# A change to a kernel

A Trainium2 kernel in raw Bass. Each change is traced through the code before it is run; then its result is given, and at the end why.

## The inputs

From the reference program:

~~~python
D_MODEL = 1024
BATCH = 1
SEQ = 512
DEPTH = 1
HEAD_DIM = 64
ATTN_SCALE = HEAD_DIM ** -0.5
SWA_Q_HEADS = 8
SWA_KV_HEADS = 2
SWA_GROUP = SWA_Q_HEADS // SWA_KV_HEADS
SWA_WINDOW = 128
SWA_BLOCK = 128
MOBA_HEADS = 8
MOBA_BLOCK = 256
MOBA_TOPK = 3
MOBA_Q_CHUNK = 32
NUM_BUCKETS = 32
MAX_EXACT = NUM_BUCKETS // 2
MAX_DISTANCE = 2048
N_ATTN_HEADS = SWA_Q_HEADS + MOBA_HEADS
SWA_Q_W = SWA_Q_HEADS * HEAD_DIM
SWA_KV_W = SWA_KV_HEADS * HEAD_DIM
MOBA_W = MOBA_HEADS * HEAD_DIM
N_BRANCHES = 2
IN_WIDTHS = (SWA_Q_W, SWA_KV_W, SWA_KV_W, MOBA_W, MOBA_W, MOBA_W, D_MODEL, D_MODEL)
IN_TOTAL = SWA_Q_W + 2 * SWA_KV_W + 3 * MOBA_W + N_BRANCHES * D_MODEL
D_FF = 4 * D_MODEL
N_MOD = 6
RMS_EPS = 1e-6
DEPTH_2 = 2
N_EVEN = (DEPTH_2 + 1) // 2
N_ODD = DEPTH_2 // 2
MIX_W = D_MODEL
A_WIDTH = MIX_W // 2
A_GROUPS = 8
A_GDIM = A_WIDTH // A_GROUPS
CHUNK = 128
B_WIDTH = MIX_W // 2
B_HEADS = 8
B_HDIM = B_WIDTH // B_HEADS
QBLOCK = 128
C_HEADS = 4
C_V = MIX_W // C_HEADS
def setup_inputs(seed=0):
    out = dict(first_inputs(seed))
    for name, value in second_inputs(seed + 1).items():
        if name != "x":
            out[name + "_2"] = value
    return out
def setup_inputs(seed=0):
    import zlib
    import numpy as np
    out = dict(_drawn_inputs(seed))
    spreads = {}
    factors = {'norm1_g': 7.591,
     'norm2_g': 2.879,
     'attn_sinks': 64.0,
     'sg_ln_g_2': 4.029,
     'sg_ln_b_2': 8.0,
     'sb_q_norm_g_2': 6.675,
     'sb_k_norm_g_2': 6.704,
     'od_conv_b_2': 8.0,
     'od_i_b_2': 64.0,
     'od_out_norm_g_2': 3.662}
    for name, (base, spread) in spreads.items():
        noise = np.random.default_rng([zlib.crc32(name.encode()), seed]).standard_normal(out[name].shape)
        drawn = base * np.exp(spread * noise) if base else spread * noise
        out[name] = jnp.asarray(drawn.astype(out[name].dtype))
    for name, factor in factors.items():
        out[name] = (out[name] * factor).astype(out[name].dtype)
    return out
~~~

## The kernel

This version passes the check below. Parts that the changes do not touch are left out, as marked.

~~~python
import itertools
from contextlib import ExitStack
import numpy as np
import concourse.bass as bass
from concourse import mybir
P = 128
S = 512
KT = 8
F32 = mybir.dt.float32
F32R = mybir.dt.float32r
ALU = mybir.AluOpType
ACT = mybir.ActivationFunctionType
AX = mybir.AxisListType.X
NEG = -1.0e30
EPS = 1e-6
NRAW = 4
NHL = 3
ARENA_N = 16800
COLS = {}
_at = 0
for _name, _n in (("ada_b", 48), ("norm1", 8), ("norm2", 8), ("final", 8), ("mix0", 8), ("mix1", 8),
                  ("mlp0", 8), ("mlp1", 8), ("sinks", 8), ("qn", 1), ("kn", 1), ("convw", 32), ("convb", 8),
                  ("ong", 8), ("ib", 1), ("fb", 1)):
    COLS[_name] = (_at, _at + _n)
    _at += _n
NPAR = _at
CC = {"ident": (0, 128), "ones": (128, 256), "bd": (256, 384), "U": (384, 512), "tri": (512, 640),
# ... lines 28 to 43 stand in the diff
            out += [(tag + "i", 8 * b + n) for n in range(8)] + [(tag + "o", 8 * b + n) for n in range(8)]
        return out
    plan += mlp("m0")
    plan += [("eq", 0), ("ek", 0)] + [("evg", c) for c in range(4)] + [("ev", c) for c in range(4)]
    plan += [(t, n) for n in (1, 2, 3) for t in ("eq", "ek")]
    plan += [("eu", n) for n in range(4)]
    plan += [("ewo", n) for n in range(8)]
    plan += mlp("m1")
    plan += [("og8", 0)] + [("oqk", n) for n in (0, 4, 1, 5, 2, 6, 3, 7)] + [("ov", c) for c in range(8)]
    plan += [("oo", n) for n in range(8)]
    plan += [("owo", n) for n in range(8)]
    plan += mlp("m2")
    return plan
PLAN = chunk_plan()
AT = {key: i for i, key in enumerate(PLAN)}
SPLITS = [key for key in PLAN if key[0] != "ada"]
NO = {key: n for n, key in enumerate(SPLITS)}
ADAS = [key for key in PLAN if key[0] == "ada"]
# ... lines 62 to 72 stand in the diff
PIECES = [(0, 512), (512, 1024), (1024, 1280)]
NORM = (0, 1, 2, 4, 5, 6)
RS = (0, 2, 4, 12, 14, 16)
BRING = {0: 1, 2: 2, 3: 3, 4: 4, 5: 5}
MLP = {"m0": 0, "m1": 32, "m2": 64}
RES = {"wo": 0, "ewo": 8, "owo": 16}
FOLD = {"m0": 0, "ewo": 8, "m1": 16, "owo": 24}
class Sems(dict):
    def __init__(self, make):
        self.make = make
# ... lines 83 to 92 stand in the diff
        def sb(name, shape, dt=F32):
            return ctx.enter_context(nc.sbuf_tensor(name, shape, dt))
        sem = Sems(lambda name: ctx.enter_context(nc.semaphore(name)))
        A, B = [[sb(f"R{b}{p}", [P, KT, S], F32R) for p in "hl"] for b in range(2)]
        WH = sb("WH", [P, NHL, 1024], F32R)
        WL = sb("WL", [P, NHL, 1024], F32R)
        RAW = sb("RAW", [P, NRAW, 1024])
        XT = sb("XT", [P, KT, S])
# ... lines 101 to 104 left out
        TMP = sb("TMP", [P, 4, S])
# ... lines 106 to 109 left out
        PSB = [ctx.enter_context(nc.psum_tensor(f"ps{i}", [P, S], F32)) for i in range(8)]
        def ps(b, lo=0, hi=S):
            return PSB[b][:, lo:hi]
        def pc(name, j=0):
            return par[:, COLS[name][0] + j:COLS[name][0] + j + 1]
# ... lines 115 to 118 left out
        def blocks(ap, n):
            return ap.rearrange("p (a b) -> p a b", a=n)
# ... lines 121 to 124 left out
        class Arena:
            def __init__(self):
                self.at = 0
            def take(self, *shape):
                n = 1
                for d in shape:
                    n *= d
                v = ARENA[:, self.at:self.at + n]
                self.at += n
                assert self.at <= ARENA_N, self.at
                if len(shape) == 2:
                    v = v.rearrange("p (a b) -> p a b", b=shape[1])
                return v
        ones1, ident = cc("ones")[:, 0:1], cc("ident")
        xs, xn = (ARENA[:, o:o + 4096].rearrange("p (a b) -> p a b", b=S) for o in (2560, 9216))
        nrs = NS[:, 7, 0:4]
        ar = Arena()
# ... lines 142 to 148 stand in the diff
        ar = Arena()
        QE, KE, VE, MX, VG = ar.take(4, S), ar.take(4, S), ar.take(4, S), ar.take(4, S), ar.take(4, S)
        LG, LB = CSB[:, 0:512], CSB[:, 512:1024]
        SQ2 = CSB[:, 0:512]
        SW, SBT, st, HN = ar.take(8, 128), ar.take(4, 128), ar.take(4, 16), ar.take(64)
        Z01, SP0, TS = ar.take(2, 1280), ar.take(1280), ar.take(384)
# ... lines 155 to 157 left out
        ar = Arena()
# ... lines 159 to 164 left out
        ar.at = at0
# ... lines 166 to 168 left out
        def rev(q, n):
            v = TR[:, q, 0:n]
            return bass.AP(v.tensor, v.offset + n - 1, [v.ap[0], [-1, n]])
        def mod_col(j):
            return mod[:, j:j + 1]
        def sync(e):
# ... lines 175 to 177 left out
            for i in range(len(PLAN)):
                r = i % NRAW
                if i >= NRAW:
                    before = PLAN[i - NRAW]
                    if before[0] == "ada":
                        e.wait_ge(sem["ada"], ADA_NO[before] + 1)
# ... lines 184 to 186 left out
            for k in range(KT):
                e.wait_ge(sem["mlp_x"], MLP["m2"] + 25 + k)
                e.dma_start(OUT[:, S * k:S * k + S], XT[:, k, :]).then_inc(sem["d_out"], 16)
            e.wait_ge(sem["d_out"], 16 * KT)
        free = {}
        def tensor(e):
            def open_bank(b):
                for name, v in free.pop(b, ()):
                    e.wait_ge(sem[name], v)
# ... lines 196 to 199 left out
            def gemm(jobs, x, ready=None, mid=None, mid_at=5):
                for k in range(KT):
                    if k == mid_at and mid is not None:
                        mid()
                    for key, b, after in jobs:
                        n = NO[key]
                        s = n % NHL
                        if k == 0:
                            e.wait_ge(sem["w_lo"], n + 1)
                            open_bank(b)
                        if ready is not None:
                            e.wait_ge(sem[ready(k)[0]], ready(k)[1])
                        w = slice(128 * k, 128 * k + 128)
                        t = three(b, WH[:, s, w], WL[:, s, w], x[0][:, k, :], x[1][:, k, :], k == 0, k == KT - 1)
                        if k == KT - 1:
                            t.then_inc(sem["mm"])
                for key, b, after in jobs:
                    free[b] = (after,)
# ... lines 218 to 265 left out
            def first_projections():
# ... lines 267 to 270 left out
                for n, (lo, hi) in enumerate(((0, 512), (512, 640))):
                    e.matmul(PSB[2 + n][0:16, 0:hi - lo], rbt[0:32, :], oh[0:32, lo:hi],
                             start=True, stop=True).then_inc(sem["vb_ps"])
                    free[2 + n] = (("vb_sb", n + 1),)
                gemm([(("ka", 0), 0, ("qkv", 5))], A)
                gemm([(("va", 0), 1, ("qkv", 6))], A)
                for c in range(4):
                    vgemm_part("vb", 0, c, A, (2, 3, 4, 5), ("tok", 0))
                e.wait_ge(sem["qkv"], 6)
                for tt in range(4):
# ... lines 281 to 391 stand in the diff
                for n in range(8):
                    i = NO["br", n]
                    s = i % NHL
                    e.wait_ge(sem["w_lo"], i + 1)
                    for half in range(2):
                        b = WIDE[(2 * n + half) % 4]
                        open_bank(b)
                        for k in range(4 * half, 4 * half + 4):
                            if n == 0:
                                e.wait_ge(sem["o_lo"], k + 1)
                            w = slice(128 * k, 128 * k + 128)
                            t = three(b, WH[:, s, w], WL[:, s, w], B[0][:, k, :], B[1][:, k, :], k % 4 == 0, k % 4 == 3)
                        t.then_inc(sem["mm" if half else "br_a"])
# ... lines 405 to 457 left out
            def head_apply(c):
                e.wait_ge(sem["hn"], 3 * c + 3)
                for m, b in ((2 * c, 3), (2 * c + 1, 7)):
                    open_bank(b)
                    for tt in range(4):
                        for r0 in (0, 64):
                            at = 8 * m + 2 * tt + r0 // 64
# ... lines 465 to 468 left out
            def spatial():
                e.wait_ge(sem["sw"], 1)
                for gp in range(4):
                    b = WIDE[(2 + gp) % 4]
                    open_bank(b)
                    for tt in range(4):
                        e.wait_ge(sem["ln2"], 4 * tt + 4)
                        for g in (2 * gp, 2 * gp + 1):
                            r0 = 64 * (g % 2)
# ... lines 478 to 481 left out
            def st_a(h):
                c, r0 = h // 2, 64 * (h % 2)
                e.wait_ge(sem["qkn"], 2 * c + 2)
                parts = [[(i, 128 * i, 128 * i + 128, 128 * i) for i in range(4)],
# ... lines 486 to 511 left out
            def st_c(h):
                r0 = 64 * (h % 2)
# ... lines 514 to 566 left out
            def ml_a(h):
                e.wait_ge(sem["silu"], 2 * h + 2)
                for i in range(4):
                    b, c0 = (2, 3, 6, 6)[i], (0, 0, 64, 320)[i]
# ... lines 571 to 609 left out
            def odd():
# ... lines 611 to 627 left out
                for h, b in enumerate((2, 3, 7, 6)):
                    open_bank(b)
                    at = CC["sel"][0] + 128 * h
# ... lines 631 to 663 left out
        def scalar(e):
            his = iter(range(len(SPLITS)))
            def hi(times=1):
                for n in itertools.islice(his, times):
                    i = AT[SPLITS[n]]
                    e.wait_ge(sem[f"raw{i % NRAW}"], 16 * (i // NRAW + 1))
                    if n >= NHL:
                        e.wait_ge(sem["mm"], n - NHL + 1)
                    e.activation(WH[:, n % NHL, :], RAW[:, i % NRAW, :], ACT.Copy).then_inc(sem["w_hi"])
# ... lines 673 to 679 left out
            def bring(i):
                e.wait_ge(sem["spr"], NORM[i] + 1)
                e.activation(SQ[:], ps(7), ACT.Copy).then_inc(sem["rb"])
            def square(i, k, x_done):
                e.wait_ge(sem[x_done[0]], x_done[1])
                if k == 0:
                    e.activation(SQ[:], XT[:, 0, :], ACT.Square).then_inc(sem["sq"])
# ... lines 687 to 689 left out
                e.activation(TMP[:, k % 4, :], XT[:, k, :], ACT.Square).then_inc(sem["sq"])
            def fold(k, g, x_done):
                e.wait_ge(sem[x_done[0]], x_done[1])
                e.activation(B[0][:, k, :], XT[:, k, :], ACT.Identity, scale=g).then_inc(sem["fhi"])
            def start():
                e.dma_start(CSB[:], bass.AP(CV.tensor, CV.offset, [[0, P], [1, 1024]])).then_inc(sem["d_c"], 16)
# ... lines 696 to 699 left out
                for k in range(KT):
                    e.wait_ge(sem[f"d_x{k - k % 2}"], 16)
                    e.activation(xs[:, k, :], XT[:, k, :], ACT.Square).then_inc(sem["sq"])
# ... lines 703 to 705 left out
                for k in range(KT):
# ... lines 707 to 713 left out
                    e.activation(A[0][:, k, :], TMP[:, k % 4, :], ACT.Copy).then_inc(sem["h1_hi"])
                hi(3)
            def keep(key, dst, b, done):
                e.wait_ge(sem["mm"], NO[key] + 1)
                e.activation(dst, ps(b), ACT.Copy).then_inc(sem[done])
            def first_projections():
# ... lines 720 to 724 left out
                keep(("va", 0), TMP[:, 0, :], 1, "qkv")
                hi(4)
                for tt in range(4):
                    if tt < 3:
                        e.wait_ge(sem["vmm"], tt + 1)
                    else:
                        e.wait_ge(sem["mm"], NO["vb", 3] + 1)
# ... lines 732 to 752 stand in the diff
            def gate_b(n, weights=False):
                keep_b = n % 2 if n < 2 else WIDE[n % 4]
                e.wait_ge(sem["mm"], NO["gb", n] + 1)
                e.activation(GB[:, n, :], ps(keep_b), ACT.Sigmoid).then_inc(sem["gb"])
                if weights:
# ... lines 758 to 789 stand in the diff
            def merge():
                for n in range(8):
                    hi()
                    e.wait_ge(sem["mrg"], 3 * n + 3)
                    e.activation(A[0][:, n, :], TMP[:, 2 * n % 4, :], ACT.Copy).then_inc(sem["br_hi"])
                for k in range(8):
                    square(1, k, ("res_x", RES["wo"] + k + 1))
                    if k:
                        hi(2 if k == 1 else 1)
            def norm2():
                sqrt(NS[:, 1, 0:4], RS[1] + 1)
                for k in range(KT):
# ... lines 802 to 806 left out
                    else:
# ... lines 808 to 810 left out
                        e.activation(B[0][:, k, :], TMP[:, j, :], ACT.Copy).then_inc(sem["h2_hi"])
            def mlp(tag, norm, then=None):
                base = MLP[tag]
                for blk in range(4):
                    for n in range(8):
                        i = 8 * blk + n
                        j, b = i % 4, WIDE[(16 * blk + n) % 4]
                        if norm is None:
# ... lines 819 to 823 left out
                            e.activation(A[0][:, n, :], TMP[:, j, :], ACT.Copy).then_inc(sem["mlp_hi"])
                            if i:
                                hi(2 if i == 1 else 1)
                        else:
# ... lines 828 to 836 left out
                            e.activation(A[0][:, n, :], TMP[:, j, :], ACT.Copy).then_inc(sem["mlp_hi"])
# ... lines 838 to 1072 left out
        def vector(e):
            los, adas = iter(range(len(SPLITS))), iter(ADAS)
            def lo(times=1):
                for n in itertools.islice(los, times):
                    i, s = AT[SPLITS[n]], n % NHL
                    e.wait_ge(sem["w_hi"], n + 1)
                    e.tensor_tensor(WL[:, s, :], RAW[:, i % NRAW, :], r32(WH[:, s, :]),
                                    ALU.subtract).then_inc(sem["w_lo"])
            def ada():
                key = next(adas)
                i, j = AT[key], key[1]
                r, c0 = i % NRAW, COLS["ada_b"][0] + j
                e.wait_ge(sem[f"raw{r}"], 16 * (i // NRAW + 1))
                e.tensor_tensor_reduce(RAW[:, r, :], RAW[:, r, :], CSB[:], 1.0, par[:, c0:c0 + 1], ALU.mult, ALU.add,
                                       mod_col(j)).then_inc(sem["ada"])
            def scale_shift(k):
                ada()
                ada()
                e.wait_ge(sem["ada"], 2 * k + 2)
                e.scalar_tensor_tensor(gs[:, 8 + k:9 + k], mod_col(8 + k), 1.0, pc("norm1", k), ALU.add,
                                       ALU.mult).then_inc(sem["g1"])
            def mean_eps(i, n):
                e.wait_ge(sem["ss"], NORM[i] + 1)
                e.tensor_scalar(n, PSB[6][:, 0:4], 1.0 / 1024, EPS, ALU.mult, ALU.add).then_inc(sem["rs"])
            def rsqrt(i, n):
                e.wait_ge(sem["sqrt"], NORM[i] + 1)
                e.reciprocal(n, n).then_inc(sem["rs"])
# ... lines 1100 to 1102 left out
            def ssq(i, k):
                if k:
                    e.wait_ge(sem["sq"], 8 * i + k + 1)
                    e.wait_ge(sem["ssq"], 7 * i + k - 1)
                    e.tensor_tensor(SQ[:], SQ[:], TMP[:, k % 4, :], ALU.add).then_inc(sem["ssq"])
            def rest(dst, k, src, hi_done, done):
                e.wait_ge(sem[hi_done[0]], hi_done[1])
                e.tensor_tensor(dst[1][:, k, :], src, r32(dst[0][:, k, :]), ALU.subtract).then_inc(sem[done])
# ... lines 1111 to 1114 left out
            def add_x(k, b, done):
                e.tensor_tensor(XT[:, k, :], ps(b), XT[:, k, :], ALU.add).then_inc(sem[done])
            def add_gated(k, b, gate, done):
                e.scalar_tensor_tensor(XT[:, k, :], ps(b), gate, XT[:, k, :], ALU.mult, ALU.add).then_inc(sem[done])
            def start():
                for k in range(1, KT):
# ... lines 1121 to 1123 left out
                    e.tensor_tensor(xs[:, 0, :], xs[:, 0, :], xs[:, k, :], ALU.add).then_inc(sem["ssq"])
# ... lines 1125 to 1133 left out
                rest(A, 7, TMP[:, 3, :], ("h1_hi", 8), "h1_lo7")
                sk = COLS["sinks"][0]
                e.tensor_scalar(nsk, par[:, sk:sk + 8], -1.0, None, ALU.mult).then_inc(sem["nsk"])
                lo(4)
            def first_projections():
                e.wait_ge(sem["d_oh"], 48)
                for n, (c0, c1) in enumerate(((0, 512), (512, 640))):
                    e.wait_ge(sem["vb_ps"], n + 1)
# ... lines 1142 to 1216 stand in the diff
                    j, j2 = 2 * n % 4, (2 * n + 1) % 4
                    b, b2 = WIDE[2 * n % 4], WIDE[(2 * n + 1) % 4]
                    e.wait_ge(sem["br_a"], n + 1)
                    e.wait_ge(sem["ga_s"], n + 1)
                    e.tensor_tensor(TMP[:, j, :], ps(b), XT[:, n, :], ALU.mult).then_inc(sem["mrg"])
                    e.wait_ge(sem["mm"], NO["br", n] + 1)
                    e.wait_ge(sem["gb"], n + 1)
                    e.tensor_tensor(TMP[:, j2, :], ps(b2), GB[:, n, :], ALU.mult).then_inc(sem["mrg"])
                    e.wait_ge(sem["mrg"], 3 * n + 2)
                    e.tensor_tensor(TMP[:, j, :], TMP[:, j, :], TMP[:, j2, :], ALU.add).then_inc(sem["mrg"])
                    rest(A, n, TMP[:, j, :], ("br_hi", n + 1), "br_lo")
                for k in range(8):
                    e.wait_ge(sem["mm"], NO["wo", k] + 1)
# ... lines 1230 to 1234 left out
            def norm2():
                n2 = COLS["norm2"][0]
                e.wait_ge(sem["ada"], 48)
# ... lines 1238 to 1247 left out
                for k in range(0, KT, 2):
                    scaled(k)
                    e.wait_ge(sem["h2_hi"], k + 1)
                    e.scalar_tensor_tensor(B[1][:, k, :], TMP[:, k % 4, :], mod_col(24 + k), r32(B[0][:, k, :]),
                                           ALU.add, ALU.subtract).then_inc(sem["h2_lo"])
# ... lines 1253 to 1271 left out
                                e.wait_ge(sem["rb"], BRING[norm])
# ... lines 1273 to 1325 left out
            def head_norm(c):
                for m in (2 * c, 2 * c + 1):
                    mul, add = (1.0, 64 * EPS) if m % 2 == 0 else (1.0 / 64, EPS)
# ... lines 1329 to 1342 left out
            def st_z(h):
# ... lines 1344 to 1349 left out
                for p, b in ((1, 3), (2, 7)):
                    c0, c1 = PIECES[p]
# ... lines 1352 to 1356 left out
            def st_zd(h):
                Z = ZR[h % 3]
                for p, b in enumerate((2, 3, 7)):
                    c0, c1 = PIECES[p]
# ... lines 1361 to 1372 left out
                e.wait_ge(sem["rb"], BRING[2])
# ... lines 1374 to 1486 left out
            def ml_a(h):
# ... lines 1488 to 1491 left out
                for m, b in enumerate((2, 3, 6)):
                    c0, c1 = ((0, 512), (512, 896), (896, 1280))[m]
                    at = 64 if m == 2 else 0
# ... lines 1495 to 1546 left out
                e.wait_ge(sem["rb"], BRING[4])
# ... lines 1548 to 1600 left out
        def gpsimd(e):
            def x_norm(k):
                e.wait_ge(sem[f"d_x{k - k % 2}"], 16)
                e.tensor_tensor(xn[:, k, :], XT[:, k, :], SQ[:], ALU.mult).then_inc(sem["xn"])
            def low(k):
                e.wait_ge(sem["h1_hi"], k + 1)
                e.tensor_tensor(A[1][:, k, :], TMP[:, k % 4, :], r32(A[0][:, k, :]), ALU.subtract).then_inc(sem["h1_lo"])
            e.wait_ge(sem["rb"], BRING[0])
# ... lines 1609 to 1617 left out
            e.dma_start(oh[0:32, :], OH[0:32]).then_inc(sem["d_oh"], 16)
            e.dma_start(ohm[0:16, :], OH[32:48]).then_inc(sem["d_oh"], 16)
            e.dma_start(rbt[0:32, :], RB).then_inc(sem["d_oh"], 16)
# ... lines 1621 to 1631 stand in the diff
            for k in (1, 3, 5, 7):
                e.wait_ge(sem["h2_hi"], k + 1)
                e.tensor_tensor(B[1][:, k, :], TMP[:, k % 4, :], r32(B[0][:, k, :]),
# ... lines 1635 to 1641 left out
            for h in range(8):
# ... lines 1643 to 1646 left out
                e.tensor_tensor(TS[:, 256:384], L[:, 896:1024], L[:, 384:512], ALU.add).then_inc(sem["ts"])
                e.tensor_tensor(TS[:, 0:128], L[:, 1024:1152], L[:, 256:384], ALU.add).then_inc(sem["ts"])
                e.wait_ge(sem["ts"], 3 * h + 1)
                e.tensor_tensor(TS[:, 128:256], L[:, 1152:1280], TS[:, 256:384], ALU.add).then_inc(sem["ts"])
# ... lines 1651 to 1653 left out
            for h in range(4):
# ... lines 1655 to 1658 left out
                e.tensor_tensor(D, Wq[:, 128:512], Wq[:, 512:896], ALU.add).then_inc(done)
                e.wait_ge(done, 3 * h + 1)
                e.tensor_tensor(D[:, 128:384], D[:, 128:384], Wq[:, 896:1152], ALU.add).then_inc(done)
                e.wait_ge(done, 3 * h + 2)
                e.tensor_tensor(D[:, 256:384], D[:, 256:384], Wq[:, 1152:1280], ALU.add).then_inc(done)
# ... lines 1664 to 1693 left out
def kernel(**inputs):
# ... lines 1695 to 1701 left out
    win, ada = v["w_in"][0], v["ada_w"][0]
# ... lines 1703 to 1716 left out
    plan = chunk_plan()
# ... lines 1718 to 1721 left out
        elif k in cols:
            W[i] = std(cols[k][:, 128 * n:128 * n + 128])
        elif k in downs:
# ... lines 1725 to 1766 left out
~~~

## The check

Each version is built for the chip and then run in the instruction-level simulator with its race detector on. The run must end, and the outputs must be finite and agree with the reference within bounds. A version can fail by a data race, a semaphore race, a deadlock, NaN or inf, wrong values, a read of memory that it has not written, or a refusal by the build. The simulator fills memory that was never written with NaN and refuses most reads of bytes that still belong to an earlier tile.

## Change 1, to the kernel above

~~~diff
--- before.py
+++ after.py
@@ -28,16 +28,20 @@
       "cmask": (640, 768), "sel": (768, 1280), "smask": (1280, 1408), "pick": (1408, 1411)}
 NCON = 1412
 NCON0 = 256
+SIDE = [("qb", n) for n in range(4)] + [("kb", n) for n in range(4)] + [("ga", n) for n in range(8)]
 def chunk_plan():
     plan = [("ada", j + d) for j in range(8) for d in (8, 0)]
     plan[4:4] = [("qa", 0), ("qa", 1), ("qa", 2)]
     plan += [("qa", 3), ("ka", 0), ("va", 0)]
     plan += [("vb", c) for c in range(4)]
-    for n, f in enumerate([("qb", n) for n in range(4)] + [("kb", n) for n in range(4)]
-                          + [("ga", n) for n in range(8)]):
-        plan += [f, ("ada", 16 + 2 * n), ("ada", 17 + 2 * n)]
-    plan += [("gb", n) for n in range(8)]
-    plan += [("br", n) for n in range(8)] + [("wo", n) for n in range(8)]
+    late = iter([("ada", j) for j in range(16, 48)])
+    f = SIDE + [("gb", n) for n in range(8)] + [("br", n) for n in range(8)]
+    plan += f[:2]
+    for n in range(8):
+        plan += [next(late), f[2 * n + 2], next(late), f[2 * n + 3], next(late)]
+    for n in range(18, 26):
+        plan += [next(late), f[n]]
+    plan += f[26:] + [("wo", n) for n in range(8)]
     def mlp(tag):
         out = []
         for b in range(4):
@@ -62,11 +66,13 @@
 ADA_NO = {key: n for n, key in enumerate(ADAS)}
 WIDE = (0, 1, 4, 5)
 OQK = (0, 4, 1, 5, 2, 6, 3, 7)
-STEPS = [("s", h) for h in (0, 4, 1, 5, 2, 6, 3, 7)] + [("m", h) for h in range(8)]
-NS_ = len(STEPS)
-SIDE = [("qb", n) for n in range(4)] + [("kb", n) for n in range(4)] + [("ga", n) for n in range(8)]
+NP = 8
+SWA_TILES = [(e, i) for e in range(2) for i in range(4)]
+MOBA_TILES = [(e, i) for i in (3, 2, 0, 1) for e in range(2)]
 TODO = [(name, n) for n in range(4) for name in ("eq", "ek")]
 MOFF = [0, 128, 384, 768]
+SPT = [0, 128, 384, 640]
+MPT = [0, 512, 1024, 896]
 OFF = [0, 512, 896, 1152]
 WID = [512, 384, 256, 128]
 LATE = {0: (512, 384), 2: (896, 128), 1: (1024, 256)}
@@ -83,10 +89,19 @@
     def __missing__(self, name):
         self[name] = self.make(name)
         return self[name]
-def qk_count(n, i):
-    return 2 * n + (1 if i < 2 else 2) if n < 8 else 16 + 3 * (n - 8) + max(i, 1)
-def tr_count(n, part):
-    return 2 * n + part + 1 if n < 8 else 16 + 3 * (n - 8) + part + 1
+def heads(j):
+    return ("s", (j, j + 4)) if j < 4 else ("m", (2 * j - 8, 2 * j - 7))
+def tiles(j):
+    return SWA_TILES if j < 4 else MOBA_TILES
+def score_at(j, e, i):
+    if j < 4:
+        return 2 + 2 * e + i // 2, 256 * (i % 2), 128 if i == 0 else 256, 256 * i
+    b, c0 = {3: (2 + 2 * e, 0), 2: (3 + 2 * e, 0), 0: (3 + 2 * e, 384), 1: (7, 256 * e)}[i]
+    return b, c0, 128 * (i + 1), MOFF[i]
+def bank_done(j, b):
+    return 8 * j + max(m for m, (e, i) in enumerate(tiles(j)) if score_at(j, e, i)[0] == b) + 1
+def turned(j):
+    return 4 * j if j < 4 else 16 + 5 * (j - 4)
 def build(nc, W, X, CV, PAR, CON, OH, LNG, LNB, SGB, SGW, RB, OUT):
     scr = nc.dram_tensor("bias_scratch", (16, 640), F32)
     with ExitStack() as ctx:
@@ -142,7 +157,8 @@
         QA, KA, QB, KB = ar.take(4, S), ar.take(1, S), ar.take(4, S), ar.take(4, S)
         VA, VB = ar.take(4, 128), ar.take(4, S)
         TR, ER, PT = ar.take(2, S), ar.take(3, 1280), ar.take(2, 1280)
-        sm, nsk = ar.take(3, 32), ar.take(8)
+        sm, nsk = ar.take(4, 32), ar.take(8)
+        ERS = [ER[:, z, :] for z in range(3)] + [TMP[:].rearrange("p a b -> p (a b)")[:, 0:1280]]
         GB = Arena().take(8, S)
         oh, ohm, vbias = (ARENA[:, 13312 + 640 * n:13952 + 640 * n] for n in range(3))
         rbt = ARENA[:, 15232:15248]
@@ -281,111 +297,114 @@
                     t = e.transpose(ps(6, 128 * tt, 128 * tt + 128), TMP[:, 0, 128 * tt:128 * tt + 128], ident)
                 t.then_inc(sem["va_tr"])
                 free[6] = (("va", 1),)
-            def swa_a(n, h):
-                c, r0 = h % 4, 64 * (h // 4)
-                if n == 0:
+            def score(j, e_, i):
+                kind, c = heads(j)[0], j % 4
+                b, c0, w, _ = score_at(j, e_, i)
+                q, k = (QA[:, c, :], KA[:, 0, :]) if kind == "s" else (QB[:, c, :], KB[:, c, :])
+                k0 = max(0, 128 * (i - 1)) if kind == "s" else 0
+                r = slice(64 * e_, 64 * e_ + 64)
+                e.matmul(ps(b, c0, c0 + w), q[r, 128 * i:128 * i + 128], k[r, k0:k0 + w],
+                         start=True, stop=True).then_inc(sem["qk"])
+            def scores(j):
+                if j == 0:
                     e.wait_ge(sem["qkv"], 5)
-                for i in range(4):
-                    b = 2 + i // 2
-                    if i % 2 == 0:
+                if j >= 4:
+                    e.wait_ge(sem["side"], j + 1)
+                if j < 4:
+                    for i in range(4):
+                        if i % 2 == 0:
+                            open_bank(2 + i // 2)
+                            open_bank(4 + i // 2)
+                        score(j, 0, i)
+                        score(j, 1, i)
+                else:
+                    for b in (2, 4):
                         open_bank(b)
-                    k0 = max(0, 128 * (i - 1))
-                    w = 128 * (i + 1) - k0
-                    t = e.matmul(ps(b, 256 * (i % 2), 256 * (i % 2) + w), QA[r0:r0 + 64, c, 128 * i:128 * i + 128],
-                                 KA[r0:r0 + 64, 0, k0:k0 + w], start=True, stop=True)
-                    if i % 2:
-                        t.then_inc(sem["qk"])
-                        free[b] = (("smx", 4 * n + i + 1),)
-            def mb_a(n, h):
-                c, r0 = h // 2, 64 * (h % 2)
-                if h % 2 == 0:
-                    e.wait_ge(sem["side"], c + 5)
-                for i, (b, c0) in enumerate([(2, 0), (2, 128), (3, 0), (7, 0)]):
-                    if i != 1:
+                    score(j, 0, 3)
+                    score(j, 1, 3)
+                    for b in (3, 5):
                         open_bank(b)
-                    w = 128 * (i + 1)
-                    t = e.matmul(ps(b, c0, c0 + w), QB[r0:r0 + 64, c, 128 * i:128 * i + 128], KB[r0:r0 + 64, c, 0:w],
-                                 start=True, stop=True)
-                    if i:
-                        t.then_inc(sem["qk"])
-                        free[b] = (("smx", 4 * n + i + 1),)
-            def swa_b(n):
-                z = n % 3
-                e.wait_ge(sem["pn"], 4 * n + 4)
-                for half in range(2):
-                    b = 4 + half
+                    score(j, 0, 2)
+                    score(j, 1, 2)
+                    open_bank(7)
+                    score(j, 0, 1)
+                    score(j, 1, 0)
+                    score(j, 0, 0)
+                    e.wait_ge(sem["qk"], 8 * j + 5)
+                    score(j, 1, 1)
+                for b in (2, 3, 4, 5) if j < 4 else (2, 3, 4, 5, 7):
+                    free[b] = (("smx", bank_done(j, b)),)
+            def turn_swa(j):
+                for m, (e_, half) in enumerate((e_, half) for e_ in range(2) for half in range(2)):
+                    b, E = 2 + m, ERS[2 * (j % 2) + e_]
                     open_bank(b)
                     for i in (2 * half, 2 * half + 1):
                         for jj in range(1 if i == 0 else 2):
-                            c0 = 256 * (i % 2) + 128 * jj
-                            t = e.transpose(ps(b, c0, c0 + 128),
-                                            ER[:, z, 256 * i + 128 * jj:256 * i + 128 * jj + 128], ident)
+                            c0 = SPT[i] - (0 if half == 0 else SPT[2]) + 128 * jj
+                            t = e.transpose(ps(b, c0, c0 + 128), E[:, 256 * i + 128 * jj:256 * i + 128 * jj + 128],
+                                            ident)
                     t.then_inc(sem["tr"])
-                    free[b] = (("ptA", 2 * n + 2),) if half == 0 else (("ptD", n + 1),)
-            def turn(n, b, group, after):
-                z = n % 3
-                open_bank(b)
-                for m, (i, jb) in enumerate((i, jb) for jb in group for i in range(jb, 4)):
-                    t = e.transpose(ps(b, 128 * m, 128 * m + 128),
-                                    ER[:, z, MOFF[i] + 128 * jb:MOFF[i] + 128 * jb + 128], ident)
-                t.then_inc(sem["tr"])
-                free[b] = (after,)
-            def swa_c(n, h):
-                q, r0 = n % 2, 64 * (h // 4)
-                e.wait_ge(sem["ptA"], 2 * n + 2)
-                e.wait_ge(sem["ptD"], n + 1)
-                if n == 0:
+                    free[b] = (("ptA", turned(j) + m + 1),)
+            def turn_moba(j):
+                groups = [(2, ((0, 0),)), (3, ((0, 1), (0, 3))), (4, ((1, 0),)), (5, ((1, 1), (1, 3))),
+                          (7, ((0, 2), (1, 2)))]
+                for m, (b, parts) in enumerate(groups):
+                    open_bank(b)
+                    c0 = 0
+                    for e_, jb in parts:
+                        for i in range(jb, 4):
+                            at = MOFF[i] + 128 * jb
+                            t = e.transpose(ps(b, c0, c0 + 128), ERS[2 * (j % 2) + e_][:, at:at + 128], ident)
+                            c0 += 128
+                    t.then_inc(sem["tr"])
+                    free[b] = (("ptA", turned(j) + m + 1),)
+            def values(j):
+                kind, hs = heads(j)
+                e.wait_ge(sem["ptA"], turned(j + 1))
+                if j == 0:
                     e.wait_ge(sem["va"], 1)
-                open_bank(6)
-                for i in range(4):
-                    js = [0] if i == 0 else [i - 1, i]
-                    for m, jb in enumerate(js):
-                        t = e.matmul(PSB[6][r0:r0 + 64, 128 * i:128 * i + 128], VA[:, jb, r0:r0 + 64],
-                                     PT[:, q, 256 * i + 128 * m:256 * i + 128 * m + 128],
-                                     start=(m == 0), stop=(m == len(js) - 1))
-                t.then_inc(sem["pv"])
-            def mb_c(n, h):
-                q, r0 = n % 2, 64 * (h % 2)
-                e.wait_ge(sem["ptA"], 2 * n + 2)
-                e.wait_ge(sem["ptD"], n + 1)
-                if h == 0:
+                if j == 4:
                     e.wait_ge(sem["tok"], 4)
                 open_bank(6)
-                for jb in range(4):
-                    t = e.matmul(PSB[6][r0:r0 + 64, 128 * jb:512], VB[:, jb, 64 * h:64 * h + 64],
-                                 PT[:, q, OFF[jb]:OFF[jb] + WID[jb]], start=(jb == 0), stop=(jb == 3))
+                if kind == "s":
+                    for i in range(4):
+                        js = [0] if i == 0 else [i - 1, i]
+                        for m, jb in enumerate(js):
+                            for e_ in range(2):
+                                at = SPT[i] + 128 * m
+                                t = e.matmul(PSB[6][64 * e_:64 * e_ + 64, 128 * i:128 * i + 128],
+                                             VA[:, jb, 64 * e_:64 * e_ + 64], PT[:, e_, at:at + 128],
+                                             start=(m == 0), stop=(m == len(js) - 1))
+                else:
+                    for jb in range(4):
+                        for e_, h in enumerate(hs):
+                            t = e.matmul(PSB[6][64 * e_:64 * e_ + 64, 128 * jb:512], VB[:, jb, 64 * h:64 * h + 64],
+                                         PT[:, e_, MPT[jb]:MPT[jb] + WID[jb]], start=(jb == 0), stop=(jb == 3))
                 t.then_inc(sem["pv"])
+                free[6] = (("o_lo", j + 1),)
             def gb(n):
                 gemm([(("gb", n), n % 2 if n < 2 else WIDE[n % 4], ("gb", n + 1))], A)
             def attention():
                 e.wait_ge(sem["d_con2"], 16)
-                for n in range(NS_ + 2):
-                    p = n - 2
+                for n in range(NP + 1):
+                    p = n - 1
+                    if n < NP:
+                        scores(n)
+                        gemm([(SIDE[2 * n], 0, ("side", 2 * n + 1))], A)
+                    else:
+                        gb(0)
                     if p >= 0:
-                        if STEPS[p][0] == "s":
-                            swa_b(p)
+                        e.wait_ge(sem["pn"], 8 * p + 8)
+                        if p < 4:
+                            turn_swa(p)
                         else:
-                            e.wait_ge(sem["pn"], 4 * p + 4)
-                            turn(p, 4, (0,), ("ptA", 2 * p + 1))
-                            turn(p, 5, (1,), ("ptD", p + 1))
-                    if n < NS_:
-                        if STEPS[n][0] == "s":
-                            swa_a(n, STEPS[n][1])
-                        else:
-                            mb_a(n, STEPS[n][1])
-                    if p >= 0 and STEPS[p][0] == "m":
-                        turn(p, 4, (2, 3), ("ptA", 2 * p + 2))
-                    if n < NS_:
-                        gemm([(SIDE[n], n % 2, ("side", n + 1))], A)
+                            turn_moba(p)
+                    if n < NP:
+                        gemm([(SIDE[2 * n + 1], 1, ("side", 2 * n + 2))], A)
                     else:
-                        gb(n - NS_)
+                        gb(1)
                     if p >= 0:
-                        if STEPS[p][0] == "s":
-                            swa_c(p, STEPS[p][1])
-                        else:
-                            mb_c(p, STEPS[p][1])
-                        if p % 2:
-                            free[6] = (("o_lo", p // 2 + 1),)
+                        values(p)
                 for n in range(2, 8):
                     gb(n)
             def merge():
@@ -732,21 +751,35 @@
                     e.activation(VB[:, tt, :], ps(2 + tt), ACT.Copy).then_inc(sem["tok"])
                 e.wait_ge(sem["va_tr"], 1)
                 e.activation(VA.rearrange("p a b -> p (a b)"), ps(6), ACT.Copy).then_inc(sem["va"])
-            def softmax(n):
-                z, swa = n % 3, n < 8
-                for i in range(4):
-                    off, w = (256 * i, 128 if i == 0 else 256) if swa else (MOFF[i], 128 * (i + 1))
-                    E = ER[:, z, off:off + w]
-                    e.wait_ge(sem["smx"], 4 * n + i + 1)
+            def softmax(j):
+                for m, (e_, i) in enumerate(tiles(j)):
+                    z, (_, _, w, off) = 2 * (j % 2) + e_, score_at(j, e_, i)
+                    E = ERS[z][:, off:off + w]
+                    e.wait_ge(sem["smx"], 8 * j + m + 1)
                     e.activation(E, E, ACT.Exp, bias=sm[:, z, i:i + 1], scale=-1.0,
                                  accum_out=sm[:, z, 8 + i:9 + i]).then_inc(sem["exp"])
-            def pt_copy(n, part, dst, src):
-                e.wait_ge(sem["tr"], tr_count(n, part))
-                if n >= 2:
-                    e.wait_ge(sem["pv"], n - 1)
+            def sinks(j):
+                z = 2 * (j % 2)
+                e.wait_ge(sem["dn"], 4 * j + 2)
+                e.activation(sm[:, z:z + 2, 16:20], sm[:, z:z + 2, 16:20], ACT.Exp).then_inc(sem["skx"])
+            def pt_copy(j, m, dst, src):
+                e.wait_ge(sem["tr"], turned(j) + m + 1)
+                if m == 0:
+                    if j:
+                        e.wait_ge(sem["pv"], j)
+                    else:
+                        e.wait_ge(sem["d_scr"], 16)
+                e.activation(dst, src, ACT.Copy).then_inc(sem["ptA"])
+            def pt_copies(j):
+                if j < 4:
+                    for e_ in range(2):
+                        pt_copy(j, 2 * e_, PT[:, e_, 0:384], ps(2 + 2 * e_, 0, 384))
+                        pt_copy(j, 2 * e_ + 1, PT[:, e_, 384:896], ps(3 + 2 * e_))
                 else:
-                    e.wait_ge(sem["d_scr"], 16)
-                e.activation(dst, src, ACT.Copy).then_inc(sem["ptA"])
+                    for e_ in range(2):
+                        pt_copy(j, 2 * e_, PT[:, e_, 0:512], ps(2 + 2 * e_))
+                        pt_copy(j, 2 * e_ + 1, PT[:, e_, 512:1024], ps(3 + 2 * e_))
+                    pt_copy(j, 4, PT[:, :, 1024:1280], blocks(ps(7), 2))
             def close(dst, pv):
                 e.wait_ge(sem[pv[0]], pv[1])
                 e.activation(dst, ps(6), ACT.Copy).then_inc(sem["o_hi"])
@@ -758,32 +791,30 @@
                     hi()
                 e.wait_ge(sem["side"], n + 9)
                 e.activation(XT[:, n, :], XT[:, n, :], ACT.Sigmoid).then_inc(sem["ga_s"])
+            def side(n):
+                name, j = SIDE[n]
+                dst = {"qb": QB, "kb": KB, "ga": XT}[name][:, j, :]
+                keep((name, j), dst, n % 2, "side")
             def attention():
-                for n in range(NS_ + 2):
-                    p, q = n - 2, n % 2
-                    if p >= 0 and p < 8:
-                        pt_copy(p, 0, PT[:, q, 0:128], ps(4, 0, 128))
-                        pt_copy(p, 0, PT[:, q, 256:512], ps(4, 256, 512))
-                    elif p >= 8:
-                        pt_copy(p, 0, PT[:, q, 0:512], ps(4))
-                    if 1 <= n <= 8:
-                        z = (n - 1) % 3
-                        e.wait_ge(sem["dn"], 3 * (n - 1) + 1)
-                        e.activation(sm[:, z, 16:20], sm[:, z, 16:20], ACT.Exp).then_inc(sem["skx"])
-                    if n < NS_:
+                for n in range(NP + 1):
+                    if n < NP:
                         softmax(n)
-                    if p >= 8:
-                        pt_copy(p, 2, PT[:, q, 896:1280], ps(4, 0, 384))
-                    if n < NS_:
-                        hi(0 if n == 0 else 2 if n == NS_ - 1 else 1)
-                        name, j = SIDE[n]
-                        dst = {"qb": QB, "kb": KB, "ga": XT}[name][:, j, :]
-                        keep((name, j), dst, n % 2, "side")
+                        if n < 4:
+                            sinks(n)
+                        hi()
+                        side(2 * n)
                     else:
                         hi()
-                        gate_b(n - NS_)
-                    if p >= 0 and p % 2:
-                        close(B[0][:, p // 2, :], ("pv", p + 1))
+                        gate_b(0)
+                    if n:
+                        pt_copies(n - 1)
+                    hi()
+                    if n < NP:
+                        side(2 * n + 1)
+                    else:
+                        gate_b(1)
+                    if n:
+                        close(B[0][:, n - 1, :], ("pv", n))
                 hi()
                 for n in range(2, 8):
                     gate_b(n, True)
@@ -1142,75 +1173,74 @@
                     e.tensor_tensor(vbias[0:16, c0:c1], PSB[2 + n][0:16, 0:c1 - c0], ohm[0:16, c0:c1],
                                     ALU.add).then_inc(sem["vb_sb"])
                 lo(5)
-            def softmax(n):
-                kind, h = STEPS[n]
-                q, z = n % 2, n % 3
-                e.wait_ge(sem[f"d_T{q}"], 16 * (n // 2 + 1))
-                if n < 3:
+            def softmax(j):
+                kind, hs = heads(j)
+                for e_ in range(2):
+                    e.wait_ge(sem[f"d_T{e_}"], 16 * (j + 1))
+                if j < 2:
                     e.wait_ge(sem["nrm0"], 8)
                     e.wait_ge(sem["d_scr"], 16)
                     e.wait_ge(sem["nsk"], 1)
                 else:
-                    e.wait_ge(sem["tr"], tr_count(n - 3, 1 if n - 3 < 8 else 2))
-                for i in range(4):
-                    e.wait_ge(sem["qk"], qk_count(n, i))
+                    e.wait_ge(sem["tr"], turned(j - 1))
+                for m, (e_, i) in enumerate(tiles(j)):
+                    z, (b, c0, w, off) = 2 * (j % 2) + e_, score_at(j, e_, i)
                     if kind == "s":
-                        b, c0, off, w, init = 2 + i // 2, 256 * (i % 2), 256 * i, 128 if i == 0 else 256, nsk[:, h:h + 1]
+                        e.wait_ge(sem["qk"], 8 * j + 2 * (i | 1) + e_ + 1)
+                        init = nsk[:, hs[e_]:hs[e_] + 1]
                     else:
-                        b, c0 = [(2, 0), (2, 128), (3, 0), (7, 0)][i]
-                        off, w, init = MOFF[i], 128 * (i + 1), 3.0e38
-                    e.tensor_tensor_reduce(ER[:, z, off:off + w], ps(b, c0, c0 + w), rev(q, w), -0.125, init, ALU.add,
-                                           ALU.min, sm[:, z, i:i + 1]).then_inc(sem["smx"])
-            def swa_n(n):
-                z, h = n % 3, STEPS[n][1]
-                sk = pc("sinks", h)
-                e.wait_ge(sem["smx"], 4 * n + 4)
-                e.tensor_scalar(sm[:, z, 16:20], sm[:, z, 0:4], sk, None, ALU.add).then_inc(sem["dn"])
-                e.wait_ge(sem["exp"], 4 * n + 4)
-                e.wait_ge(sem["skx"], n + 1)
-                e.tensor_tensor(sm[:, z, 16:20], sm[:, z, 16:20], sm[:, z, 8:12], ALU.add).then_inc(sem["dn"])
-                e.wait_ge(sem["dn"], 3 * n + 2)
-                e.reciprocal(sm[:, z, 20:24], sm[:, z, 16:20]).then_inc(sem["dn"])
-                e.wait_ge(sem["dn"], 3 * n + 3)
-                for i in range(4):
-                    E = ER[:, z, 256 * i:256 * i + (128 if i == 0 else 256)]
+                        e.wait_ge(sem["qk"], 8 * j + {3: 1 + e_, 2: 7 - e_, 0: 7 - e_, 1: 8}[i])
+                        init = 3.0e38
+                    e.tensor_tensor_reduce(ERS[z][:, off:off + w], ps(b, c0, c0 + w), rev(e_, w), -0.125, init,
+                                           ALU.add, ALU.min, sm[:, z, i:i + 1]).then_inc(sem["smx"])
+            def swa_sinks(j):
+                for e_, h in enumerate(heads(j)[1]):
+                    z = 2 * (j % 2) + e_
+                    e.wait_ge(sem["smx"], 8 * j + 8)
+                    e.tensor_scalar(sm[:, z, 16:20], sm[:, z, 0:4], pc("sinks", h), None, ALU.add).then_inc(sem["dn"])
+            def scale_all(j):
+                for e_, i in tiles(j):
+                    z, (_, _, w, off) = 2 * (j % 2) + e_, score_at(j, e_, i)
+                    E = ERS[z][:, off:off + w]
                     e.tensor_scalar(E, E, sm[:, z, 20 + i:21 + i], None, ALU.mult).then_inc(sem["pn"])
-            def mb_n(n):
-                z = n % 3
-                e.wait_ge(sem["exp"], 4 * n + 4)
-                e.reciprocal(sm[:, z, 20:24], sm[:, z, 8:12]).then_inc(sem["dn"])
-                e.wait_ge(sem["dn"], 24 + n - 7)
-                for i in range(4):
-                    E = ER[:, z, MOFF[i]:MOFF[i] + 128 * (i + 1)]
-                    e.tensor_scalar(E, E, sm[:, z, 20 + i:21 + i], None, ALU.mult).then_inc(sem["pn"])
-            def pt_copy(n):
-                q = n % 2
-                lo_, w = (512, 512) if n < 8 else (512, 384)
-                e.wait_ge(sem["tr"], tr_count(n, 1))
-                if n >= 2:
-                    e.wait_ge(sem["pv"], n - 1)
-                else:
-                    e.wait_ge(sem["d_scr"], 16)
-                e.tensor_copy(PT[:, q, lo_:lo_ + w], ps(5, 0, w)).then_inc(sem["ptD"])
+            def swa_n(j):
+                m = sm[:, 2 * (j % 2):2 * (j % 2) + 2, :]
+                e.wait_ge(sem["exp"], 8 * j + 8)
+                e.wait_ge(sem["skx"], j + 1)
+                e.tensor_tensor(m[:, :, 16:20], m[:, :, 16:20], m[:, :, 8:12], ALU.add).then_inc(sem["dn"])
+                e.wait_ge(sem["dn"], 4 * j + 3)
+                e.reciprocal(m[:, :, 20:24], m[:, :, 16:20]).then_inc(sem["dn"])
+                e.wait_ge(sem["dn"], 4 * j + 4)
+                scale_all(j)
+            def mb_n(j):
+                m = sm[:, 2 * (j % 2):2 * (j % 2) + 2, :]
+                e.wait_ge(sem["exp"], 8 * j + 8)
+                e.reciprocal(m[:, :, 20:24], m[:, :, 8:12]).then_inc(sem["dn"])
+                e.wait_ge(sem["dn"], 16 + j - 3)
+                scale_all(j)
             def close(m, dst, k):
                 e.wait_ge(sem["o_hi"], m + 1)
                 e.tensor_tensor(dst[1][:, k, :], ps(6), r32(dst[0][:, k, :]), ALU.subtract).then_inc(sem["o_lo"])
             def attention():
-                for n in range(NS_ + 2):
-                    p = n - 2
-                    if p >= 0:
-                        pt_copy(p)
-                    if 1 <= n <= NS_:
-                        (swa_n if n - 1 < 8 else mb_n)(n - 1)
-                    if n < NS_:
+                for n in range(NP + 1):
+                    if n < NP:
                         softmax(n)
-                    lo(0 if n == 0 else 2 if n == NS_ - 1 else 1)
-                    if n < NS_:
+                        if n < 4:
+                            swa_sinks(n)
+                    ada()
+                    lo()
+                    if n < NP:
+                        (swa_n if n < 4 else mb_n)(n)
+                    ada()
+                    lo()
+                    if n < NP:
                         ada()
-                        ada()
-                    if p >= 0 and p % 2:
-                        close(p // 2, B, p // 2)
-                lo(7)
+                    if n:
+                        close(n - 1, B, n - 1)
+                for n in range(6):
+                    ada()
+                    lo()
+                lo()
             def merge():
                 for n in range(8):
                     lo()
@@ -1621,11 +1651,13 @@
             e.wait_ge(sem["vb_sb"], 2)
             e.dma_start(scr.ap(), vbias[0:16, :]).then_inc(sem["d_scr"], 16)
             e.wait_ge(sem["d_scr"], 16)
-            for n, (kind, h) in enumerate(STEPS):
-                q, gh, w = n % 2, h if kind == "s" else 8 + h, 256 if kind == "s" else 512
-                if n >= 2:
-                    e.wait_ge(sem["smx"], 4 * (n - 1))
-                e.dma_start(TR[:, q, 0:w], bass.AP(scr, 640 * gh, [[1, P], [1, w]])).then_inc(sem[f"d_T{q}"], 16)
+            for j in range(NP):
+                kind, hs = heads(j)
+                if j:
+                    e.wait_ge(sem["smx"], 8 * j)
+                for e_, h in enumerate(hs):
+                    gh, w = (h, 256) if kind == "s" else (8 + h, 512)
+                    e.dma_start(TR[:, e_, 0:w], bass.AP(scr, 640 * gh, [[1, P], [1, w]])).then_inc(sem[f"d_T{e_}"], 16)
             for n in range(8):
                 e.wait_ge(sem["mrg"], 3 * n + 1)
                 e.dma_start(XT[:, n, :], X[:, S * n:S * n + S]).then_inc(sem[f"d_r{n}"], 16)
~~~

### Trace

1. The diff in order.
   - `SIDE` moves up, and `chunk_plan` interleaves `ada` chunks 16..47 with `f`.
   - `STEPS`, `NS_`, `qk_count` and `tr_count` go. `NP`, `heads`, `tiles`, `score_at`, `bank_done`, `turned`, `SPT` and `MPT` come.
   - `sm` grows from 3 to 4 rows. `ERS` has a fourth buffer in `TMP`.
   - Tensor: `score`/`scores` use banks 2-5 and 7, `turn_*` the same banks, `values` bank 6. Tensor raises qk, tr and pv, and waits on side among others.
   - Scalar: paired softmax, `sinks`, every PT copy, two `hi()` per trip.
   - Vector: paired softmax and normalising, `ada`/`lo` regrouped, `ptD` gone.
   - Gpsimd: two TR loads per pair.

2. Space. QA, KA, QB, KB end at 6656, VA/VB at 9216, TR at 10240, ER at 14080, PT at 16640, `sm` at 16768, `nsk` at 16776. The limit is 16800, so the assert holds.

3. Does the weight ring still turn? The old plan was f0 a16 a17 f1 a18 a19 f2. In it f2 reuses a17's slot, and old trip 0 had `lo(0)`. So at most f0 and f1 were split before attention, and index 11 (f1) was needed by trip 1's `side` gemm.
   - The old `lo(2)` on trip 15 then reaches f17 (gb1), which agrees with 12 splits done on entry.
   - New plan: f0 f1 | a16 f2 a17 f3 a18 | a19 f4 a20 f5 a21. Vector trip 0 does ada, lo, ada, lo, ada = a16 f2 a17 f3 a18, the plan's own order. Trip 7 ends with f17 and a39.
   - Trip 8 takes a40 f18 a41 f19, and the tail a42 f20 .. a47 f25, then f26. Adas: 24+2+6 = 32. Splits: 18+7 = 25, as before. Scalar has 16+2 `hi()`, then the unchanged tail.
   - Consumption equals load order, so no slot waits on a later one.

4. `hi` against `mm`. Trip n's first `hi` is index 12+2n and waits mm 10+2n, which is side 2n-1, issued on the previous trip. The second is index 13+2n and waits mm 11+2n, side 2n, whose gemm precedes `turn`. On trip 8, index 28 waits mm 26 (side 15) and index 29 waits mm 27 (gb0). All are reachable.

5. SWA scores. The order is (e0,i0),(e1,i0),(e0,i1),(e1,i1).. with one `qk` each. Vector waits `8*j + 2*(i|1) + e_ + 1`: bank 2 at 3, bank 4 at 4, bank 3 at 7, bank 5 at 8. Those are exactly the last writes of each bank, so Vector never reads a bank that is being written.

6. MOBA scores. The order is 1:(0,3) bank 2, 2:(1,3) bank 4, 3:(0,2) bank 3, 4:(1,2) bank 5, 5:(0,1) bank 7, 6:(1,0) bank 5, 7:(0,0) bank 3, 8:(1,1) bank 7. Vector waits are 1, 2, then 7 for bank 3, 6 for bank 5, 8 for bank 7. They match the last writes.
   - Could the two row tiles meet in one bank? The Trainium skill's PSUM page says TensorE writes from different row tiles into one bank and quadrant collide. For e=0 and e=1 the banks differ except bank 7. There `e.wait_ge(sem["qk"], 8 * j + 5)` stands before `score(j, 1, 1)`, so (0,1) has completed.
   - Transposes use all rows, but reach each bank only after `open_bank` waits its `smx`. The next scores wait `ptA`.

7. Counts. `smx`, `exp` and `pn` each rise 8 per pair. `tr` and `ptA` rise 4 for SWA and 5 for MOBA. `turned(4)` = 16 and `turned(8)` = 36. `dn` rises 2+1+1 per SWA pair; `sinks` waits 4j+2, later waits are 4j+3 and 4j+4. MOBA pair 4 waits 17, after 16+1. `pv` rises one per pair, and scalar's close waits n for pair n-1.

8. Layout of PT. SWA half 0 fills 128+256 = 384 columns, copied to 0:384; half 1 fills 512, copied to 384:896. `SPT` is 0, 128, 384, 640. MOBA e0: bank 2 holds jb0 (512), bank 3 holds jb1 (384) and jb3 (128), landing at 512 and 896. Bank 7 holds 256 per e, copied to 1024:1280. `MPT` = [0,512,1024,896] with `WID` agrees. Every copied column was written.

9. `values`. PT is now one buffer. The copy at m = 0 waits `pv` >= j, so pair j-1's reads are done. The outputs sit in partitions 0-63 and 64-127, different quadrants, so by the PSUM page one group's start flag does not clear the other's bits. Within a half, groups run in sequence. `free[6]` is `o_lo` j+1, and Vector closes every pair. Heads (j, j+4) and (2j-8, 2j-7) map to the same chunks and halves as before.

10. Who else owns `ERS[3]`, columns 0:1280 of `TMP`? First write: Vector's softmax(1). `va` in `TMP[:, 0, :]` is read by transposes issued before any `qk`, and matmuls complete in order; Vector waits qk >= 8+3. The gpsimd `low` reads raise `h1_lo`, which PE waits for in `first_projections` before any `qk`, and Vector waits `qk`. Merge's first TMP write waits `br_a`, behind turn(7). `ER[:, 2]` overlaps `xn` and `oh`; for j < 2 the waits on `nrm0`, `d_scr` and earlier `vb_ps` cover it.

11. Reuse of ERS and `sm` after two pairs. softmax(j) waits `tr` >= turned(j-1), pair j-2's transposes. Normalising j-2 waited exp 8(j-2)+8, so scalar's bias reads were over. TR: gpsimd waits smx 8j before both loads, and Vector has waited both d_T counts; each semaphore has one load in flight.

12. Cycle check for trip n: Vector softmax(n) needs scores(n), which need ptA of pair n-2, made on scalar's trip n-1. turn(n-1) needs pn(n-1) from Vector's trip n-1 and smx(n). Scalar's `pt_copies` follow softmax(n), `hi` and side 2n, all fed before the turn. Vector's second `lo` waits the `hi` after those copies, which asks nothing later of Vector. No cycle appears. On trip 8, gb0 and gb1 use banks 0 and 1, freed by side 15 and 16.

13. GB overlaps QA to QB (0:4096). gb0 overwrites QA chunk 0 after scores(3), and later gates come after scores(7). Whether left-out later phases count on `qk`, `tr` or `smx` totals is not printed.

14. Weighing: every count, bank and overlay traced closes. The riskiest new access is the second row tile's write to bank 7, closed by the `qk` wait of 8j+5. Next comes `TMP` as fourth buffer, closed by PE order and `qk`. The forecast is a pass, with the unseen lines as the remaining doubt.

Verdict before the run: it passes the check (chance of passing: 85 in 100).

### Result

The version passed the check. It also gave the right result on a Trainium2 chip.

## Why change 1 passed

A near version failed with a data race:

~~~text
PsumBankConflict: PSUM bank conflict (core 0): PE WRITE(ps7) and the earlier PE WRITE(ps7) both use PSUM bank 7, partitions 0-31, and nothing orders them: the earlier instruction is PE instruction #567 and engine PE is only synchronized with PE instructions through #524. PSUM collision: two Tensor Engine matmuls from different row tiles (stationary operands at SBUF partitions 0 and 64, tiling mode 64x128) write the same PSUM bank quadrant (partitions 0-127 and 0-127) without ordering. The PE array runs different row tiles of one tiling mode concurrently; on trn2 this is NRT error 1004 (PSUM_COLLISION) at 4 or more fp32 columns per matmul and silently wrong sums at 1-2 columns.
[cut]
~~~

From that version to this one:

~~~diff
--- before.py
+++ after.py
@@ -331,4 +331,5 @@
                     score(j, 1, 0)
                     score(j, 0, 0)
+                    e.wait_ge(sem["qk"], 8 * j + 5)
                     score(j, 1, 1)
                 for b in (2, 3, 4, 5) if j < 4 else (2, 3, 4, 5, 7):
~~~

The riskiest place is bank 7 in the MOBA pairs. `score_at` maps tile i = 1 of both heads to `(7, 256 * e)`. Head e = 0 reads rows 0-63 and e = 1 reads rows 64-127, so two different row tiles write one bank, at disjoint columns. Program order on the Tensor Engine is not enough here: the Trainium skill's PSUM page says row tiles of one tiling mode that write one bank and quadrant collide, and software must order them.

The line `e.wait_ge(sem["qk"], 8 * j + 5)` before `score(j, 1, 1)` gives that order. Every score increments `qk` once, and `score(j, 0, 1)` is the fifth of its pair, so the count 8j + 5 means it has completed.

The near version differs only by that line. Its message names two PE writes to `ps7` with stationary operands at partitions 0 and 64, and PE synchronized with itself only through #524 while the earlier write is #567. The pair is likely `score(j, 0, 1)` and `score(j, 1, 1)`. In every other score bank only one head's row tile writes: 2 and 3 for e = 0, 4 and 5 for e = 1. The transposes open a bank after its `smx` count. The version itself also gave the right result on a chip; the near version on a chip is not run.

The trace in hindsight. The forecast was right. Step 6 decided it: it listed the eight MOBA scores in order, found bank 7 shared by both row tiles, and closed it with the count 8j + 5. The recount agrees, as do the reader's waits 1, 2, 7, 6 and 8. One inference in step 3 is weaker than it reads: "12 splits done on entry" rests on left-out `hi` and `lo` calls, since the old trip 1 made a split itself before its gemm was needed. Step 4's indices inherit that start. The pass settles this doubt for the run, and also step 13's open doubt about later phases that may count on `qk`, `tr` or `smx`.

To carry over. When a change interleaves matmuls whose operands start at partitions 0 and 64, list the PSUM bank of each in issue order; where both row tiles, in one tiling mode, write one bank and quadrant, look for a completion wait or an explicit drain between them, since queue order does not separate them.
